# A change to a kernel

A Trainium2 kernel in raw Bass for eight cores. Each change is traced through the code before it is run; then its result is given, and at the end why.

## The inputs

From the reference program:

~~~python
D_MODEL = 1024
BATCH = 32
SEQ = 2048
DEPTH = 1
N_META = 16
D_CONV = D_MODEL
CONV_WIDTH = 3
GLA_HEADS = 4
DK = D_MODEL // 2
DV = D_MODEL
HEAD_K = DK // GLA_HEADS
HEAD_V = DV // GLA_HEADS
GATE_RANK = 16
GATE_NORMALIZER = 16.0
CHUNK = 64
EPS = 1e-6
IN_SPLITS = (D_CONV, D_CONV, D_CONV, D_CONV, DK, DK, DV, DV, GATE_RANK, GATE_RANK, D_MODEL, D_MODEL)
N_IN = sum(IN_SPLITS)
kernel_name = "hybrid_gated_shortconv_bigla_block"
def setup_inputs(seed: int = 0) -> dict:
    key = jax.random.key(seed)
    ks = jax.random.split(key, 16)
    nrm = lambda k, shape, scale: jax.random.normal(k, shape, jnp.float32) * scale
    return {
        "x": nrm(ks[0], (BATCH, SEQ, D_MODEL), 1.0),
        "meta_tokens": nrm(ks[1], (N_META, D_MODEL), 1.0),
        "norm_pre": 1.0 + nrm(ks[2], (DEPTH, D_MODEL), 0.05),
        "w_in": nrm(ks[3], (DEPTH, D_MODEL, N_IN), D_MODEL ** -0.5),
        "conv_w": nrm(ks[4], (DEPTH, CONV_WIDTH, D_CONV), CONV_WIDTH ** -0.5),
        "w_gate_fwd": nrm(ks[5], (DEPTH, GATE_RANK, DK), GATE_RANK ** -0.5),
        "b_gate_fwd": nrm(ks[6], (DEPTH, DK), 0.1),
        "w_gate_bwd": nrm(ks[7], (DEPTH, GATE_RANK, DK), GATE_RANK ** -0.5),
        "b_gate_bwd": nrm(ks[8], (DEPTH, DK), 0.1),
        "gla_norm": 1.0 + nrm(ks[9], (DEPTH, HEAD_V), 0.05),
        "w_out_conv": nrm(ks[10], (DEPTH, D_CONV, D_MODEL), D_CONV ** -0.5),
        "w_out_gla": nrm(ks[11], (DEPTH, DV, D_MODEL), DV ** -0.5),
        "w_merge_out": nrm(ks[12], (DEPTH, D_MODEL, D_MODEL), D_MODEL ** -0.5),
        "norm_post": 1.0 + nrm(ks[13], (DEPTH, D_MODEL), 0.05),
    }
~~~

## The kernel

This version passes the check below. Parts that the changes do not touch are left out, as marked.

~~~python
import numpy as np
import ml_dtypes
from contextlib import ExitStack
import concourse.bass as bass
import concourse.mybir as mybir
from concourse.bass_utils import run_bass_kernel_spmd
F32 = mybir.dt.float32
BF16 = mybir.dt.bfloat16
U16 = mybir.dt.uint16
AF = mybir.ActivationFunctionType
ALU = mybir.AluOpType
N_CORES = 8
D = 1024
SEQ = 2048
EPS = 1e-6
KB = 1024
# ... lines 17 to 48 left out
class Gauge:
    def __init__(self, name):
        self.name, self.waits, self.us, self.nbytes, self.func = name, [], 0.0, 0, None
    def wait_ge(self, unit, value):
        self.waits.append(unit)
    def follows(self, *unit):
        self.waits.append(unit)
    def then_inc(self, sem, n):
        return self
# ... lines 58 to 68 left out
        elif func in (AF.Silu, AF.Tanh):
# ... lines 70 to 76 left out
    def tensor_tensor(self, out, in0, in1, op):
        if op == ALU.pow:
            return self.spend(0.6)
        return self._two(out, in0, in1)
# ... lines 81 to 92 left out
    def dma_start(self, out, in_, transpose=False):
        n = cols(in_) * in_.shape[0]
        self.nbytes += n * (4 if in_.dtype == F32 else 2) * (2 if transpose else 1)
        return self.spend(1.1 if transpose else 1.0 if self.name == "pool" else 0.06)
class Plan:
# ... lines 98 to 101 left out
        self.engine, self.place, self.bank, self.before = {}, {}, {}, {}
    def add(self, unit, engines, rank):
        self.units.append((unit, engines, rank))
    def make(self, gauge_of):
        end, due, cands = {}, {}, {e: [] for e in self.order}
        after, missing, users = {}, {}, {}
        info = {}
        known = {u for u, _, _ in self.units}
        for seq, (u, engines, rank) in enumerate(self.units):
            g = {e: gauge_of(e, u) for e in engines}
            first = g[engines[0]]
            for w in first.waits:
                assert w in known, (u, w)
            after[u] = list(dict.fromkeys(first.waits))
# ... lines 116 to 221 left out
class Waiter:
    def __init__(self, e):
        self.e, self.seen = e, {}
    def wait_ge(self, sem, value):
        if self.seen.get(sem.name, 0) < value:
            self.e.wait_ge(sem, value)
            self.seen[sem.name] = value
    def follows(self, *unit):
        pass
def build_program(NB):
    nc = bass.Bass("TRN2", target_bir_lowering=False, dynamic_dma_scratch_size=2048)
    def din(name, shape, dt=F32):
        return nc.dram_tensor(name, list(shape), dt, kind="ExternalInput").ap()
    x_d = din("x", [NB, SEQ, D])
# ... lines 236 to 247 left out
    y_d = nc.dram_tensor("y", [NB, SEQ, D], F32, kind="ExternalOutput").ap()
# ... lines 249 to 260 left out
    def at(region, off, n, dt=BF16, p=(0, 128)):
        size = 4 if dt == F32 else 2
        ap = REG[region][p[0]:p[1], off // 2:(off + n * size) // 2]
        return ap if dt == BF16 else ap.bitcast(dt)
    gpre = sb("gpre", [128, D], F32)
    gpost = sb("gpost", [128, D], F32)
# ... lines 267 to 282 left out
    CONST = {"gbias": (gbias[:], gbias_d), "gpre": (gpre[:], gpre_d), "ident": (ident[:], ident_d),
             "smask": (smask[:], smask_d), "convw": (convw[:], convw_d), "maskb": (maskb[:], maskb_d),
             "glag": (glag[:], glag_d), "gpost": (gpost[:], gpost_d)}
# ... lines 286 to 291 left out
    def x_buf(b, i):
        if b == 0:
            return i, (at("onT", i * 4096, 1024, F32) if i < 8 else at("GR", (i - 8) * 4096, 1024, F32)), False
# ... lines 295 to 302 left out
    def us_buf(b, i):
        if b == 0:
            n = i % 4
            return at("ycX", n * 2048, 1024) if n < 2 else at("ycT", (4 + n) * 2048, 1024)
# ... lines 307 to 309 left out
    def stat_of(kind, n):
        base = {"x": 0, "o": 64, "y": 96, "m": 128}[kind]
        return stat[:, base + n * 4:base + n * 4 + 4]
    LO_SLOT = (2, 0, 2, 0)
    def slot(s, h):
        return (1 if h else LO_SLOT[s]) * 16 * KB
    def kin(s, h, d, a=0, n=1024):
        return at("GR", slot(s, h) + d * 2048 + a * 2, n)
    def qin(s, h, d, a=0, n=1024):
        return at("GR", slot(s, h) + 4096 + d * 2048 + a * 2, n)
    def vbuf(s, h, i, n=256):
        return at("GR", slot(s, h) + 8192 + i * 512, n)
    def sf(s, h, i):
        return at("GR", slot(s, h) + 12288 + i * 512, 256)
# ... lines 324 to 333 left out
    def ktb(t, a, n):
        return at("KT", KB + t * 512 + a * 2, n)
    def tf(t):
        return at("TF", t * KB, 256, F32)
    def tb(t):
        return at("TB", t * KB, 256, F32)
# ... lines 340 to 347 left out
    def rs_buf(i):
        return at("CS", 15 * KB, 512) if i else at("OX", 0, 512)
    def yc(hh, j, t, n):
        return at("ycX" if hh and j < 2 else "ycT", j * 2048 + t * 2, n)
    def acc(g, i, s):
        return at("CS", (0 if g < 2 else 8192) + (i * 2 + s) * 2048, 512, F32)
    def quarter(hh, g, i, s):
# ... lines 355 to 358 left out
        if (i, s) == (0, 1):
            return at("KT", 0, 512, F32) if hh else at("W1", 0, 512, F32)
        return at("ON", 0, 512, F32) if hh else at("W1", 2048, 512, F32)
    def sum_buf(b, hh, what, n, c, m=512):
        if what == "u":
            return at("GR", 32 * KB + "T1 T2 T3 T4".split().index(n) * 4096 + c * 1024, m)
        region = "AT" if what == "y" else "OS" if b or hh else "GR"
        return at(region, "T1 T2 T4".split().index(n) * 4096 + c * 1024, m)
    def view(hh, what, c, s):
        if what == "u":
            return strips("uT", 2048, c, hh * 1024 + s * 512)
        if what == "o":
            return strips("onT", 2048, c, hh * 1024 + s * 512)
        return strips("ycX" if hh and c < 2 else "ycT", 1024, c, s * 512)
    def mT(d, a, n):
# ... lines 374 to 383 stand in the diff
    e1m = at("MT", 288, 16, F32)
    kinm = at("MT", 352, 16)
# ... lines 386 to 392 left out
    def wsrc(t, blk):
        off, n = BLK_OFF[blk]
        return t[off // 256:(off + 128 * n) // 256, :].rearrange("(p a) n -> p (a n)", p=128)
    LOADS = {"W1": [], "W2": [], "WV": []}
    LOADED = {}
    PRIOR = {"W1": [], "W2": [], "WV": []}
    def reserve(pool, key, blk, kind, off, size, ends, first):
        n = len(LOADS[pool])
        LOADED[key] = n
        before = []
        covered = set()
        for m in range(n - 1, -1, -1):
            o, z = LOADS[pool][m][2:4]
            mine = {x for x in range(max(off, o), min(off + size, o + z), 512)} - covered
            if mine:
                before.append(m)
                covered |= mine
        PRIOR[pool].append(before)
        LOADS[pool].append((blk, kind, off, size, first, ends))
# ... lines 412 to 415 left out
    ring = {"W1": 0, "c": 0}
    def reserve_c(key, blk, ends, first):
# ... lines 418 to 452 stand in the diff
            reserve_conv(b, 1, j, ("cc", "cx"))
            if j > 2:
# ... lines 455 to 458 left out
    def where(key):
        return "W1" if key[0] in ("k", "q", "lr") or (key[0] == "r" and key[2] >= 6) else "W2"
    def w_ap(key, a, n):
        pool = where(key)
        return at(pool, LOADS[pool][LOADED[key]][2] + a * 2, n)
    def w_load(key):
        pool = where(key)
        return "wl", pool, LOADED[key]
# ... lines 467 to 473 stand in the diff
        return "s6", b, hh, 2, 3, "m3"
    def y_last(b, hh):
        return "s6", b, hh, 1, 3, "m3"
    def o_last(b, hh):
        return "s6", b, hh, 3, 3, "m3"
    def half_before(b, s, h):
        return (b, s, 0) if h else (b, s - 1, 1) if s else (b - 1, 3, 1)
    def slot_free(b, s, h):
# ... lines 482 to 487 left out
        if h or s:
            return [("t7", b - 1, 1, 7)]
        return [u_last(b - 1, 1)]
# ... lines 491 to 495 left out
    def banks_of(u):
        if u[0] == "s6":
            return 1 if u[5] in ("m1", "m2", "m5") else 0
        return {"t7": 2, "g": 2, "mst": 1}.get(u[0], 1)
    def freed_by(u):
        k = u[0]
        if k == "s6":
            b, hh, g, p, m = u[1:]
            return {"m1": fin(b, hh, g, p, 1, 0), "m2": ("fo", b, hh, g, p, 0, 0), "m5": ("fo", b, hh, g, p, 0, 1)}[m]
# ... lines 505 to 510 left out
        return ({"mtr": "mev", "mlr": "mle", "mg": "mgx", "mk": "mke", "mktr": "mkt", "mv": "mve", "mst": "mse",
                 "lr": "lre", "g": "gx", "k": "ke", "q": "qe", "v": "ve", "S": "cpp", "O": "nm", "r": "rsl",
                 "cc": "cca", "cx": "cxm", "z": "zs", "cb": "cbm", "t7": "sc7"}[k],) + u[1:]
    plan = Plan(banks_of, freed_by)
    book = {"sems": None}
    def signal(u):
# ... lines 517 to 527 left out
        if k == "wl":
            _, kind, off, _, first, _ = LOADS[u[1]][u[2]]
            return "wl", u[1], kind, off, "cast" if first else "load"
        if k == "wb":
            return "wb", u[1], LOADS[u[1]][u[2]][2]
        if k == "pl":
            return "pl", u[1] % 2
# ... lines 535 to 541 stand in the diff
            return k, "sp"
        if k[0] == "m":
            return "meta", plan.engine.get(u)
# ... lines 545 to 549 left out
    DMAS = ("x", "ft", "bt", "ox", "wl", "wb", "pl", "ps", "ldx", "yst", "const", "woc", "wo", "tfi", "sms", "xm", "cwg")
    def done(*u):
        if book["sems"] is None:
            return u, 0
        return book["sems"][signal(u)], book["value"][u]
    def sig(*u):
        if book["sems"] is None:
            return None, 0
        return book["sems"][signal(u)], 16 if u[0] in DMAS or signal(u)[:2] == ("st", "d") else 1
# ... lines 559 to 562 left out
    def pair(*u):
        return psp[plan.bank[u][0] // 2 if u in plan.bank else 0]
# ... lines 565 to 567 left out
    def tensor_program(e, q, order):
# ... lines 569 to 575 left out
        for u in order:
# ... lines 577 to 627 left out
            elif kind == "lr":
# ... lines 629 to 631 left out
                if b:
                    q.follows("s6", b - 1, 1, 3, 3, "m7")
                for k in range(8):
                    for blk in range(2):
                        for d in range(2):
                            po = 64 * blk + 32 * d
                            last = e.matmul(bank(*u)[po:po + 16, 0:512], lhsT=w_ap(("lr", b, 0), k * 32 + d * 16, 16),
                                            rhs=uT(k, h * 1024 + blk * 512, 512), start=k == 0, stop=k == 7)
# ... lines 640 to 651 left out
            elif kind in ("k", "q"):
                b, s, h, blk = a
# ... lines 654 to 660 left out
                project(bank(*u), (kind, b, s), h * 1024 + blk * 512, 512).then_inc(*sig(*u))
# ... lines 662 to 713 left out
            elif kind == "O":
# ... lines 715 to 718 left out
                for z in range(2):
                    i = n1 - z
                    out = bank(*u)[:, z * 256:(z + 1) * 256]
                    first = n == 0 and z == 0
# ... lines 723 to 756 left out
            elif kind == "s6":
# ... lines 758 to 760 left out
                key, part, what = {"m1": ("a", 2, "B11"), "m2": ("a", 3, "B21"), "m5": ("a", 1, "T1"), "m6": ("a", 0, "T2"),
# ... lines 762 to 772 left out
                if what[0] == "T":
                    for c in (0, 1):
                        q.wait_ge(*done("t" + src, b, hh, c, "T1 T3 T2 T4".split().index(what)))
# ... lines 776 to 792 left out
            elif kind == "t7":
                b, hh, il = a
                for z in range(4):
                    q.wait_ge(*done("wo", b, z))
                for p in range(4):
                    for i in range(2):
                        q.wait_ge(*done("ad", b, hh, p, i, il // 4))
# ... lines 800 to 804 left out
    def copy_to(e, out, in_, scale=None):
# ... lines 806 to 810 left out
        return e.tensor_scalar(out=out, in0=in_, scalar1=scale, scalar2=1.0 if on_pool else None, op0=ALU.mult,
                               op1=ALU.mult if on_pool else ALU.bypass)
    def evacuate(e, q, u):
# ... lines 814 to 819 left out
        elif kind == "lre":
            b, h = a
            q.wait_ge(*done("lr", b, h))
            if b:
                q.wait_ge(*done(*fin(b - 1, 1, 2, 3, 0, 1)))
# ... lines 825 to 827 left out
        elif kind in ("ke", "qe"):
            b, s, h, blk = a
            me = "k" if kind == "ke" else "q"
            q.wait_ge(*done(me, b, s, h, blk))
# ... lines 832 to 834 left out
            elif b:
                q.wait_ge(*done(*y_last(b - 1, 1)))
                for i in (6, 7):
                    q.wait_ge(*done("st", b, i))
            out = kraw(blk * 512, 512) if me == "k" else qraw(blk * 512, 512)
            copy_to(e, out, bank(me, b, s, h, blk)[:, 0:512], None if me == "k" else 128.0 ** -0.5).then_inc(*sig(*u))
# ... lines 841 to 868 left out
        elif kind in ("tu", "ty", "to"):
            b, hh, c, n = a
            what, c2 = kind[1], 2 * c
            if n == 0 and kind == "tu":
# ... lines 873 to 875 left out
                if hh:
                    for i in (6, 7):
                        q.wait_ge(*done("yst", b, 0, i))
                else:
                    q.wait_ge(*done("O", b, 2, 7))
            elif n == 0 and kind == "ty":
# ... lines 882 to 884 left out
                if hh:
                    q.wait_ge(*done(*y_last(b, 0)))
# ... lines 887 to 893 left out
            elif n == 0:
# ... lines 895 to 897 left out
                if hh:
                    q.wait_ge(*done(*o_last(b, 0)))
                    if not b:
# ... lines 901 to 907 stand in the diff
            else:
                q.wait_ge(*done(kind, b, hh, c, n - 1))
# ... lines 910 to 912 left out
            def two(name):
                if name == "T3" and what != "u":
                    return view(hh, what, c2, 1)
                return sum_buf(b, hh, what, name, c2, 1024).rearrange("p (c t) -> p c t", c=2)
            if n == 0:
                out, x, y, op = two("T1"), view(hh, what, c2, 1), view(hh, what, c2, 0), ALU.subtract
            elif n == 1:
                out, x, y, op = two("T3"), view(hh, what, c2 + 4, 1), view(hh, what, c2, 1), ALU.subtract
            elif n == 2:
                out, x, y, op = two("T2"), two("T3"), view(hh, what, c2, 0), ALU.add
            else:
                out, x, y, op = two("T4"), view(hh, what, c2 + 4, 0), two("T2"), ALU.subtract
            e.tensor_tensor(out=out, in0=x, in1=y, op=op).then_inc(*sig(*u))
        elif kind == "ad7":
# ... lines 927 to 933 stand in the diff
                q.wait_ge(*done("pl", n))
                if n >= (1 if n > NX else 2):
# ... lines 936 to 948 left out
    def prep_raw(n, i, m=1):
        return at("OS", n % 2 * 4096 + i * 1024, 256 * m, F32)
    def prep_out(n, i, m=1):
        return at("ycX", i * 512, 256 * m) if n % 2 and n < NX else at("OS", 8192 + i * 512, 256 * m)
    CUTS = (((0, 342), (342, 342), (684, 341)), ((0, 512), (512, 512)))
    def scalar_program(e, q, order):
        halves = []
        for u in order:
            kind, a = u[0], u[1:]
            if kind in ("sa", "msq"):
                if kind == "sa":
# ... lines 960 to 967 left out
                    else:
                        q.wait_ge(*done(*y_last(b - 1, int(i >= 8))))
                    out, acc_ = split(us_buf(b, i), two), stat_of("x", i)[:, 0:1]
                else:
                    q.wait_ge(*done("xm"))
                    src, out, acc_ = metax, metau, stat_of("m", 0)[0:16, 0:1]
# ... lines 974 to 988 left out
            elif kind == "mgk":
# ... lines 990 to 995 left out
                e.activation(out=stat_of("m", 1 + s)[:, 0:1], in_=e1m[:, 15:16], func=AF.Exp, scale=-1.0 / 16.0).then_inc(*sig(*u))
# ... lines 997 to 1002 left out
            elif kind == "gx":
# ... lines 1004 to 1009 left out
                elif b:
                    for i in (4, 5):
                        q.wait_ge(*done("sc", b, i))
                    q.wait_ge(*done(*y_last(b - 1, 1)))
                e.activation(out=e1(d), in_=pair("g", b, s, h, d)[:, :], func=AF.Exp, bias=ngb[:, 2 * s + d:2 * s + d + 1],
# ... lines 1015 to 1018 left out
            elif kind == "ek":
# ... lines 1020 to 1028 left out
                ends = e1(d)[:, 0:1024:128] if d else e1(d)[:, 127:1024:128]
                e.activation(out=dcol[:, (s % 2) * 2 + h, d, :], in_=ends, func=AF.Exp, scale=-1.0 / 16.0).then_inc(*sig(*u))
# ... lines 1031 to 1096 left out
            elif kind == "sn":
                b, hh, g, p, i, s = a
                me = (b, hh, g, p)
                q.wait_ge(*done("s6", *me, {(0, 0): "m1", (0, 1): "m6", (1, 1): "m7"}[(i, s)]))
                quarter_free(q, b, hh, g, p, i, s)
                e.activation(out=quarter(hh, g, i, s), in_=bank("s6", *me, "m1"), func=AF.Copy).then_inc(*sig(*u))
            elif kind == "th":
                b, hh, g, p, i, s = a
                me = (b, hh, g, p)
                if (i, s) == (1, 0):
                    q.wait_ge(*done("s6", *me, "m4"))
                    src = bank("s6", *me, "m1")
# ... lines 1109 to 1114 left out
            elif kind == "sq7":
                b, hh, il = a
                q.wait_ge(*done("t7", *a))
                q.wait_ge(*done("be", b, 3, 7, 0))
                if il or hh:
                    q.wait_ge(*done("sq7", b, hh if il else 0, il - 1 if il else 7))
                e.activation(out=at("TB", 0, 1024), in_=pair("t7", *a)[:, :], func=AF.Square, scale=1.0 / 32.0,
                             accum_out=stat_of("y", il)[:, 0:1]).then_inc(*sig(*u))
# ... lines 1123 to 1125 left out
        if hh and j in (2, 3):
# ... lines 1127 to 1150 left out
    def quarter_free(q, b, hh, g, p, i, s):
# ... lines 1152 to 1155 left out
        if g == pair_[1]:
            q.wait_ge(*done(*fin(b, hh, pair_[0], p, i, s)))
        elif p:
            q.wait_ge(*done(*fin(b, hh, pair_[1], p - 1, i, s)))
        elif g in GATE:
# ... lines 1161 to 1163 left out
            if hh:
                q.wait_ge(*done(*fin(b, 0, 2, 3, 0, 1)))
        elif (i, s) == (0, 0):
            if hh:
                q.wait_ge(*done(*fin(b, 0, 3, 3, 0, 0)))
# ... lines 1169 to 1177 left out
                for n in (6, 7):
                    for z in range(2):
                        q.wait_ge(*done("ox", b, 3, n, z))
# ... lines 1181 to 1187 stand in the diff
            return e.scalar_tensor_tensor(out=out, in0=in0, scalar=scalar, in1=in1, op0=op0, op1=op1)
        for u in order:
            kind, a = u[0], u[1:]
            if kind == "ngb":
                q.wait_ge(*done("const", "gbias"))
                e.tensor_scalar(out=ngb[:], in0=gbias[:], scalar1=-1.0, scalar2=None, op0=ALU.mult, op1=ALU.bypass).then_inc(*sig(*u))
            elif kind == "sc":
# ... lines 1195 to 1200 left out
                scaled(split(us_buf(b, i), two), src, stat_of("x", i)[:, 2:3], split(gpre[:], two), ALU.mult, ALU.mult).then_inc(*sig(*u))
            elif kind == "msc":
                q.wait_ge(*done("mrs"))
                q.wait_ge(*done("const", "gpre"))
                scaled(metau, metax, stat_of("m", 0)[0:16, 2:3], gpre[0:16, :], ALU.mult, ALU.mult).then_inc(*sig(*u))
# ... lines 1206 to 1208 left out
            elif kind == "mgs":
# ... lines 1210 to 1212 left out
                e.tensor_tensor_scan(out=e1m, data0=smask[:, 0:16], data1=e1m, initial=0.0, op0=ALU.mult, op1=ALU.add).then_inc(*sig(*u))
# ... lines 1214 to 1219 left out
            elif kind == "mkin":
# ... lines 1221 to 1223 left out
                e.tensor_tensor(out=kinm, in0=krm, in1=kinm, op=ALU.mult).then_inc(*sig(*u))
# ... lines 1225 to 1230 left out
            elif kind == "mse":
# ... lines 1232 to 1236 left out
                e.tensor_scalar(out=tf(1), in0=bank("mst", s)[:, 0:256], scalar1=stat_of("m", 1 + s)[:, 0:1], scalar2=None,
                                op0=ALU.mult, op1=ALU.bypass).then_inc(*sig(*u))
            elif kind == "scan":
# ... lines 1240 to 1243 left out
                e.tensor_tensor_scan(out=row, data0=smask[:], data1=row, initial=0.0, op0=ALU.mult, op1=ALU.add).then_inc(*sig(*u))
            elif kind in ("km", "qm"):
# ... lines 1246 to 1248 left out
                for blk in range(2):
                    q.wait_ge(*done("ke" if k else "qe", b, s, h, blk))
                out = (kin if k else qin)(s, h, d)
                e.tensor_tensor(out=out, in0=out, in1=kraw() if k else qraw(), op=ALU.mult).then_inc(*sig(*u))
            elif kind == "fs":
# ... lines 1254 to 1262 left out
                else:
# ... lines 1264 to 1268 left out
                    scaled(tf(t % 2), tf((t + 1) % 2), dc(s, (t - 1) // 8, 0, (t - 1) % 8), add, ALU.mult, ALU.add).then_inc(*sig(*u))
            elif kind == "bs":
# ... lines 1271 to 1282 left out
                else:
# ... lines 1284 to 1292 left out
                    scaled(tb((t + 1) % 2), tb(t % 2), dc(s, ph, 1, pn1 - p % 2), add, ALU.mult, ALU.add).then_inc(*sig(*u))
# ... lines 1294 to 1298 left out
            elif kind == "nm":
# ... lines 1300 to 1306 left out
                if s == 0 and n < 2 and b:
                    q.wait_ge(*done(*fin(b - 1, 1, 3, 3, 1, 1)))
                for z in range(2):
                    last = scaled(at("ON", n % 2 * KB + (1 - z) * 512, 256), bank("O", b, s, n)[:, z * 256:(z + 1) * 256],
                                  stat_of("o", n)[:, 2 + z:3 + z], glag[:], ALU.mult, ALU.mult)
                last.then_inc(*sig(*u))
            elif kind == "rm":
# ... lines 1314 to 1318 left out
                e.tensor_tensor(out=onT(j, n * 512, 512), in0=onT(j, n * 512, 512), in1=rs_buf(n % 2), op=ALU.mult).then_inc(*sig(*u))
            elif kind == "cxm":
# ... lines 1321 to 1332 left out
                last = e.tensor_tensor(out=pv(j, 1 + c, n), in0=bank("cx", *a)[:, 0:n], in1=ccb(hh, p, n), op=ALU.mult)
                if b == 0 and hh == 0 and p == 2:
                    last = e.tensor_tensor(out=pmeta[:, j:j + 1], in0=bank("cx", *a)[:, n:n + 1], in1=ccb(hh, p, n + 1)[:, n:n + 1], op=ALU.mult)
                last.then_inc(*sig(*u))
            elif kind in ("t0", "t2"):
# ... lines 1338 to 1344 left out
                scaled(tcb(n), pv(j, x + n * 512, 512), convw[:, j, x:x + 1], tcb(n), ALU.mult, ALU.add).then_inc(*sig(*u))
            elif kind == "cbm":
# ... lines 1347 to 1351 left out
                        q.wait_ge(*done("st", b, i))
                    if not b:
                        q.wait_ge(*done("ps", 17))
# ... lines 1355 to 1366 stand in the diff
                e.tensor_tensor(out=yc(hh, j, n * 512, 512), in0=bank("cb", *a)[:, 0:512], in1=tcb(n), op=ALU.mult).then_inc(*sig(*u))
            elif kind == "fo":
                b, hh, g, p, i, s = a
                me = (b, hh, g, p)
                q.wait_ge(*done("s6", *me, {(0, 0): "m2", (1, 1): "m5", (0, 1): "m3"}[(i, s)]))
                q.wait_ge(*done("sn", *a))
                src = bank("s6", *me, "m2" if (i, s) == (0, 0) else "m5")
                e.tensor_tensor(out=quarter(hh, g, i, s), in0=src, in1=quarter(hh, g, i, s), op=ALU.add).then_inc(*sig(*u))
            elif kind == "si":
                b, hh, g, p, i, s = a
                me = (b, hh, g, p)
                if (i, s) == (1, 0):
                    q.wait_ge(*done("s6", *me, "m4"))
                    src = bank("s6", *me, "m1")
# ... lines 1381 to 1383 left out
                q.wait_ge(*done("th", b, hh, g - 1, p, i, s))
                scaled(acc(g, i, s), acc(g, i, s), 1.0, src, ALU.add, ALU.mult).then_inc(*sig(*u))
            elif kind == "sc7":
# ... lines 1387 to 1397 stand in the diff
        q.wait_ge(*done("fs", b, s - 1, 1, 6))
        q.wait_ge(*done("fe", b, s - 1, 1, 6))
        q.wait_ge(*done("fe", b, s - 1, 1, 7))
    def gpsimd_program(e, q, order):
        halves = []
        def rsqrt(u, out, in_, eps, n, np_=128):
            e.tensor_scalar(out=out, in0=in_, scalar1=eps, scalar2=1.0, op0=ALU.add, op1=ALU.mult).then_inc(*halfway("pool"))
# ... lines 1405 to 1408 left out
        for u in order:
# ... lines 1410 to 1414 left out
            elif kind == "wl":
                pool, n = a
                load_free(q, pool, n)
                if n == 0 or n == LOADED["v", 0, 0]:
                    q.follows("sa", 0, 1 if pool == "W1" else 2 if n else 3)
                e.dma_start(out=w_whole(pool, n), in_=wsrc(w_d, LOADS[pool][n][0])).then_inc(*sig(*u))
            elif kind == "woc":
                d, = a
                q.follows("z", 0, 0, d, 1)
                off = BLK_OFF["wo", 0][0] // 256
                part = [t[off:off + 128 * 32, :].rearrange("(p a) n -> p a n", p=128)[:, 4 * d:4 * d + 4, :] for t in (wsc_d, w_d)]
                e.dma_start(out=part[0], in_=part[1]).then_inc(*sig(*u))
            elif kind in ("sb", "mrs"):
                q.wait_ge(*done("cst"))
                if kind == "sb":
                    q.wait_ge(*done("sa", *a))
                    ms = stat_of("x", a[1])
                    rsqrt(u, ms[:, 2:3], ms[:, 0:1], EPS, 1)
                else:
                    q.wait_ge(*done("msq"))
                    ms = stat_of("m", 0)
                    rsqrt(u, ms[0:16, 2:3], ms[0:16, 0:1], EPS, 1, 16)
            elif kind == "rs":
                q.wait_ge(*done("sq", *a))
                ms = stat_of("o", a[2])
                rsqrt(u, ms[:, 2:4], ms[:, 0:2], EPS, 2)
            elif kind == "rs7":
                q.wait_ge(*done("sq7", *a))
                ms = stat_of("y", a[2])
# ... lines 1444 to 1462 left out
            elif kind == "zm":
# ... lines 1464 to 1466 left out
                e.tensor_tensor(out=tcb(n), in0=tcb(n), in1=szb(n), op=ALU.mult).then_inc(*sig(*u))
            elif kind == "ad":
# ... lines 1469 to 1473 left out
                else:
                    q.wait_ge(*done("t7", b, 0, 7))
# ... lines 1476 to 1489 left out
                else:
                    q.wait_ge(*done("pc3", n))
                    e.tensor_tensor(out=prep_out(n, 6), in0=prep_raw(n, 1), in1=prep_raw(n, 2), op=ALU.subtract).then_inc(*sig(*u))
# ... lines 1493 to 1501 stand in the diff
            kind, a = u[0], u[1:]
            if kind == "const":
# ... lines 1504 to 1506 left out
                elif a[0] == "gpost":
# ... lines 1508 to 1512 left out
            elif kind == "x":
                b, i = a
                n, dst, two = x_buf(b, i)
                src = x_d[b, i * 128:(i + 1) * 128, :]
# ... lines 1517 to 1521 left out
                else:
                    q.follows("z", b - 1, 1, 3, 0)
                    q.wait_ge(*done(*(o_last(b - 1, 0) if n < 4 else y_last(b - 1, 0))))
                e.dma_start(out=dst, in_=split(src, two)).then_inc(*sig(*u))
            elif kind == "st":
                b, i = a
                q.wait_ge(*done("sc", b, i))
                if b:
                    q.wait_ge(*done(*u_last(b - 1, int(i >= 8))))
                dst = REG["uT"][:, :].rearrange("p (k t) -> p k t", k=8)[:, :, i * 128:(i + 1) * 128]
                e.dma_start(out=dst, in_=us_buf(b, i), transpose=True).then_inc(*sig(*u))
            elif kind == "wl":
                pool, n = a
                blk, what = LOADS[pool][n][:2]
                load_free(q, pool, n)
                if what in "ab":
                    g, p = blk
                    x = (p * 4 + g) * 2
                    for z in range(2):
                        q.wait_ge(*done("ps", x + z))
# ... lines 1542 to 1552 stand in the diff
                q.wait_ge(*done("wl", pool, n))
                e.dma_start(out=wsrc(wsc_d, LOADS[pool][n][0]), in_=w_whole(pool, n)).then_inc(*sig(*u))
            elif kind == "wo":
# ... lines 1556 to 1559 left out
                if not b:
                    q.wait_ge(*done(*o_last(0, 0)))
                e.dma_start(out=at("GR", z * 4096, 2048), in_=wsrc(wsc_d, ("wo", 0))[:, z * 2048:(z + 1) * 2048]).then_inc(*sig(*u))
# ... lines 1563 to 1582 left out
            elif kind == "tfi":
# ... lines 1584 to 1587 left out
                else:
                    q.wait_ge(*done(*fin(b - 1, 1, 3, 3, 0, 0)))
                e.dma_start(out=tf(1), in_=smeta_d[s]).then_inc(*sig(*u))
            elif kind == "ft":
# ... lines 1592 to 1598 left out
                if b and not s and not h:
                    q.wait_ge(*done(*fin(b - 1, 1, 3, 3, 0, 1)))
                dst = ktf(g if b else 0, 0, 512)
                e.dma_start(out=dst.rearrange("p (c t) -> p c t", t=128), in_=kin(s, h, 0, g * 512, 512), transpose=True).then_inc(*sig(*u))
            elif kind == "bt":
# ... lines 1604 to 1609 left out
                if b and not s and n < 2:
                    q.wait_ge(*done(*fin(b - 1, 1, 3, 3, 0, 1)))
# ... lines 1612 to 1614 left out
            elif kind == "ox":
# ... lines 1616 to 1618 left out
                if b:
                    q.wait_ge(*done(*o_last(b - 1, 1)))
                t = int(n < 4) * 1024 + (6 - 2 * (n % 4) + z) * 128
                full = REG["onT"][:, :].rearrange("p (k t) -> p k t", t=2048)
# ... lines 1623 to 1641 stand in the diff
    PE, ACT, DVE, POOL, SP = ("pe",), ("act",), ("dve",), ("pool",), ("sp",)
    AD, VP, AVP = ("act", "dve"), ("dve", "pool"), ("act", "dve", "pool")
    (R_META, R_FT, R_BT, R_OX, R_O, R_EV, R_B, R_NM, R_RS, R_T7, R_SUM, R_CONV, R_X, R_F2, R_F1, R_PREP, R_D1, R_D2) = range(18)
# ... lines 1645 to 1684 left out
    def add_heads(b):
        for s in range(4):
            for h in range(2):
# ... lines 1688 to 1702 left out
                for k in ("k", "q"):
                    for blk in range(2):
                        add(PE, R_D1, k, b, s, h, blk)
                        add(AD, R_EV, k + "e", b, s, h, blk)
# ... lines 1707 to 1742 left out
    def add_dense(rank, u):
# ... lines 1744 to 1760 left out
        elif kind == "t7":
            b, hh, il = u[1:]
            add(SP, R_T7, "ldx", b, hh, il)
            add(ACT, R_EV, "sq7", b, hh, il)
            add(POOL, R_T7, "rs7", b, hh, il)
            add(DVE, R_EV, "sc7", b, hh, il)
            add(VP, R_T7, "ad7", b, hh, il)
            add(SP, R_T7, "yst", b, hh, il)
    def conv_units(b, convs, with_r):
        out = []
        for i, (hh, j) in enumerate(convs):
# ... lines 1772 to 1780 left out
    def add_stage6(b, hh):
# ... lines 1782 to 1792 left out
        for p in range(4):
            for g in range(4):
                line += [(g, p, m) for m in ("m1", "m2", "m5", "m6")]
                if old:
                    line += [old + ("m4",), old + ("m3",)]
                line.append((g, p, "m7"))
                old = (g, p)
        line += [old + ("m4",), old + ("m3",)]
# ... lines 1801 to 1803 left out
        for g, p, m in line:
            u = ("s6", b, hh, g, p, m)
            if not hh and (g, p) == (0, 0) and m in ("m6", "m7"):
# ... lines 1807 to 1810 left out
            if not hh and (g, p) == (3, 3) and m in ("m4", "m3"):
                add_dense(R_D2, ("cc", b, 1, 2, int(m == "m3")))
# ... lines 1813 to 1818 left out
            elif m == "m6":
                add(ACT, R_EV, "sn", *me, 0, 1)
                add(ACT if g in GATE else DVE, R_EV, *fin(*me, 0, 0))
            elif m == "m7":
                add(ACT, R_EV, "sn", *me, 1, 1)
                add(DVE, R_EV, "fo", *me, 1, 1)
                add(ACT if g in GATE else DVE, R_EV, *fin(*me, 1, 1))
            elif m == "m3":
                add(DVE, R_EV, "fo", *me, 0, 1)
                add(ACT if g in GATE else DVE, R_EV, *fin(*me, 1, 0))
                add(ACT if g in GATE else DVE, R_EV, *fin(*me, 0, 1))
# ... lines 1830 to 1840 left out
    for c in ("smask", "convw", "maskb", "glag", "gpost"):
        add(SP, R_X, "const", c)
    add(DVE, R_META, "ngb")
    add_stage0(0)
    plan.units = [v for i, v in enumerate(plan.units) if v[0] != ("x", 0, 0) or i < 2]
    add_meta()
# ... lines 1847 to 1853 stand in the diff
        add(("act", "pool"), R_PREP, "pc0", n)
        for k in ("pc1", "pc2", "pc3", "pc4"):
            add(POOL, R_PREP, k, n)
# ... lines 1857 to 1860 left out
    for b in range(NB):
        for z in range(4):
            add(SP, R_X, "wo", b, z)
        add_heads(b)
        first = [(0, j) for j in range(8)] + [(1, 0), (1, 1)]
        for c in first + [(1, j) for j in range(2, 8)]:
            add_conv(b, *c)
        for u in conv_units(b, first, True):
# ... lines 1869 to 1872 left out
        t7 = [("t7", b, 0, il) for il in range(8)]
        for n, u in enumerate(conv_units(b, [(1, j) for j in range(2, 8)], False)):
            if t7 and (n % 4 == 3 if b else n > 13 and n % 3 == 2):
                add_dense(R_D2, t7.pop(0))
            if u[:1] + u[2:4] != ("cc", 1, 2):
                add_dense(R_D2, u)
        for u in t7:
            add_dense(R_D2, u)
        add_stage6(b, 1)
        for il in range(8):
            add_dense(R_D2, ("t7", b, 1, il))
# ... lines 1884 to 1889 left out
    value = {}
    for engine in ("pe", "act", "dve", "pool", "sp"):
        for u in plan.order[engine]:
            s = signal(u)
            each = 32 if u[0] == "ps" else 16 if u[0] in DMAS or s[:2] == ("st", "d") else 1
            count[s] = count.get(s, 0) + each
            value[u] = count[s]
# ... lines 1897 to 1902 stand in the diff
    with nc.Block() as block:
        @block.tensor
        def _(e):
# ... lines 1906 to 1916 left out
        def _(e):
            q = Waiter(e)
            sync_program(e, q, plan.order["sp"])
            for b in range(NB):
                for hh in range(2):
                    for il in range(8):
                        q.wait_ge(*done("yst", b, hh, il))
    es.close()
    return nc, plan
def _blocks(w_in, w_o):
    cols = {"cb": C_CB, "cc": C_CC, "cx": C_CX, "z": C_CZ, "k": C_K, "q": C_Q, "r": C_R}
    out = np.empty((W_TOTAL,), np.float32)
    for g in GROUPS:
        for (name, j) in g:
# ... lines 1931 to 1935 left out
            elif name == "wo":
# ... lines 1937 to 1981 left out
def kernel(**inputs):
    NB = inputs["x"].shape[0] // N_CORES
# ... lines 1984 to 1990 left out
~~~

## The check

Each version is built for the chip and then run in the instruction-level simulator with its race detector on. The run must end, and the outputs must be finite and agree with the reference within bounds. A version can fail by a data race, a semaphore race, a deadlock, NaN or inf, wrong values, a read of memory that it has not written, or a refusal by the build. The simulator fills memory that was never written with NaN and refuses most reads of bytes that still belong to an earlier tile. The race detector takes semaphore waits and drains, with what follows from them, as order. Queue order serves between TensorE's matmuls and transposes, except in the row-tile case below; on another engine it does not order a compute instruction's write after an earlier compute instruction's read, whatever the distance. It also counts as data races, when nothing orders them, two engines on one PSUM bank and 32-partition quadrant, reads included; two matmuls from different row tiles of one tiling mode into one bank and quadrant; and two Pool instructions in which different Q7 cores both read or both write the same 16 partitions, the cores being counted from each operand's start partition. A wait on an engine's compute instruction covers its earlier compute instructions. Most reads of SBUF or PSUM bytes last written under another tensor's name are refused, padding included.

## Change 1, to the kernel above

~~~diff
--- before.py
+++ after.py
@@ -374,10 +374,13 @@
         return at("GR", 16 * KB + d * 2048 + a * 2, n)
     def wo_ap(d, a, n):
         return at("GR", d * 2048 + a * 2, n)
-    def xres(hh, i):
+    NXR, NY = (2, 4), (2, 3)
+    def xres(hh, il):
+        i = il % NXR[hh]
         return at("ycT", i * 4096, 1024, F32) if hh else at("GR", 32 * KB + i * 4096, 1024, F32)
-    def yout(hh, i):
-        return at("ycT", 8192 + i * 4096, 1024, F32) if hh else at("GR", 40 * KB + i * 4096, 1024, F32)
+    def yout(hh, il):
+        i = il % NY[hh]
+        return at("OS", i * 4096, 1024, F32) if hh else at("GR", 40 * KB + i * 4096, 1024, F32)
     metax = at("CS", 0, 1024, F32, (0, 16))
     metau = at("CS", 4096, 1024, BF16, (0, 16))
     lrm = at("MT", 256, 16, BF16, (0, 16))
@@ -418,35 +421,37 @@
         i = ring["c"] % 5
         ring["c"] += 1
         reserve("W2", key, blk, "c", i * 2048, 2048, ends, first)
+    def use(n):
+        return n + 1 if n < 2 else 0
     def reserve_conv(b, hh, j, part):
         ends = {"cc": ("cc", b, hh, j, last_piece(hh)), "cx": ("cx", b, hh, j, last_piece(hh)),
                 "z": ("z", b, hh, j, 1), "cb": ("cb", b, hh, j, 1)}
         for n in part:
-            reserve_c((n, b, hh, j), (n, j), ends[n], b == 0 and hh == 0)
+            reserve_c((n, b, hh, j), (n, j), ends[n], 2 * int(b == 0 and hh == 0))
     def reserve_groups(b, hh):
         for p in range(4):
             for g in range(4):
                 x = group_no(g, p)
-                reserve("W2", ("a", b, hh, g, p), (g, p), "a", 10 * KB if x % 2 else 0, 4096, ("s6", b, hh, g, p, "m6"), False)
-                reserve("W2", ("b", b, hh, g, p), (g, p), "b", 7168 if x % 2 else 4096, 3072, ("s6", b, hh, g, p, "m3"), False)
+                reserve("W2", ("a", b, hh, g, p), (g, p), "a", 10 * KB if x % 2 else 0, 4096, ("s6", b, hh, g, p, "m6"), 0)
+                reserve("W2", ("b", b, hh, g, p), (g, p), "b", 7168 if x % 2 else 4096, 3072, ("s6", b, hh, g, p, "m3"), 0)
     for b in range(NB):
         for n, (what, s) in enumerate([("k", 0), ("q", 0), ("lr", 0), ("k", 1), ("q", 1), ("k", 2), ("q", 2), ("k", 3), ("q", 3)]):
             ends = ("lr", b, 1) if what == "lr" else (what, b, s, 1, 1)
-            reserve("W1", (what, b, s), (what, s), "c", n % 3 * 2048, 2048, ends, b == 0)
+            reserve("W1", (what, b, s), (what, s), "c", n % 3 * 2048, 2048, ends, use(b))
         for j in (6, 7):
-            reserve("W1", ("r", b, j), ("r", j), "c", 4096, 2048, ("r", b, j, 3), b == 0)
+            reserve("W1", ("r", b, j), ("r", j), "c", 4096, 2048, ("r", b, j, 3), use(b))
         convs = [(0, j) for j in range(8)] + [(1, 0), (1, 1)]
         ring["c"] = 4
         for i, (hh, j) in enumerate(convs):
             reserve_conv(b, hh, j, ("cc", "cx"))
             if i > 3:
-                reserve_c(("r", b, i - 4), ("r", i - 4), ("r", b, i - 4, 3), b == 0)
+                reserve_c(("r", b, i - 4), ("r", i - 4), ("r", b, i - 4, 3), use(b))
             if i:
                 reserve_conv(b, *convs[i - 1], ("cb",))
             reserve_conv(b, hh, j, ("z",))
         reserve_conv(b, 1, 1, ("cb",))
         for s in range(4):
-            reserve("W2", ("v", b, s), ("v", s), "v", 10 * KB, 4096, ("v", b, s, 1, 3), b == 0)
+            reserve("W2", ("v", b, s), ("v", s), "v", 10 * KB, 4096, ("v", b, s, 1, 3), use(b))
         reserve_groups(b, 0)
         ring["c"] = 1
         for j in range(2, 8):
@@ -467,7 +472,7 @@
     def w_whole(pool, n):
         blk, kind, off, size, _, _ = LOADS[pool][n]
         return at(pool, off, size // 2 if kind in "ab" else BLK_OFF[blk][1])
-    FIRST = {LOADS[p][n][0]: (p, n) for p in ("W1", "W2") for n in range(len(LOADS[p])) if LOADS[p][n][4]}
+    KEPT = {LOADS[p][n][0]: (p, n) for p in ("W1", "W2") for n in range(len(LOADS[p])) if LOADS[p][n][4] == 2}
     def fin(b, hh, g, p, i, s):
         return ("th" if g in GATE else "si", b, hh, g, p, i, s)
     def u_last(b, hh):
@@ -535,7 +540,7 @@
         if k == "ps":
             return "ps", u[1] % 2 if u[1] < NX else 0
         if k in ("ldx", "yst"):
-            return k, u[3] % 2
+            return k, u[3] % (NXR if k == "ldx" else NY)[u[2]]
         if k == "const":
             return ("const", "tables") if u[1] in TABLES else u
         if k in ("sms", "xm"):
@@ -901,7 +906,8 @@
                         for m in (28, 29, 30, 31):
                             q.wait_ge(*done("ps", m))
                 elif b:
-                    q.wait_ge(*done(*o_last(b - 1, 1)))
+                    for i in (5, 6, 7):
+                        q.wait_ge(*done("yst", b - 1, 1, i))
                 else:
                     q.wait_ge(*done("O", b, 3, 7))
                     q.wait_ge(*done("sc", b, 15))
@@ -927,7 +933,7 @@
             b, hh, il = a
             q.wait_ge(*done("sc7", b, hh, il))
             q.wait_ge(*done("ldx", b, hh, il))
-            e.tensor_tensor(out=yout(hh, il % 2), in0=yout(hh, il % 2), in1=xres(hh, il % 2), op=ALU.add).then_inc(*sig(*u))
+            e.tensor_tensor(out=yout(hh, il), in0=yout(hh, il), in1=xres(hh, il), op=ALU.add).then_inc(*sig(*u))
         elif kind in ("pc0", "pc5"):
             n, = a
             if kind == "pc0":
@@ -1181,7 +1187,7 @@
         else:
             for key in (("q", b, 2), ("k", b, 3)):
                 q.wait_ge(*done(*key, 1, 1))
-                if not b:
+                if b == 1:
                     q.wait_ge(*done("wb", "W1", LOADED[key]))
     def vector_program(e, q, order):
         def scaled(out, in0, scalar, in1, op0, op1):
@@ -1355,12 +1361,7 @@
                 elif hh:
                     q.wait_ge(*done(*y_last(b, 0)))
                 elif b:
-                    if j < 4:
-                        for i in (6, 7):
-                            q.wait_ge(*done("ad7", b - 1, 1, i))
-                    else:
-                        for i in (6, 7):
-                            q.wait_ge(*done("yst", b - 1, 1, i))
+                    q.wait_ge(*done("ad7", b - 1, 1, 4 + j // 2))
                 elif j >= 6:
                     for i in range(8, 16):
                         q.wait_ge(*done("st", 0, i))
@@ -1387,11 +1388,13 @@
                 b, hh, il = a
                 q.wait_ge(*done("rs7", *a))
                 q.wait_ge(*done("const", "gpost"))
-                if il >= 2:
-                    q.wait_ge(*done("yst", b, hh, il - 2))
+                if il >= NY[hh]:
+                    q.wait_ge(*done("yst", b, hh, il - NY[hh]))
                 else:
-                    q.wait_ge(*done(*(y_last(b, 1) if hh else u_last(b, 0))))
-                scaled(yout(hh, il % 2), pair("t7", *a)[:, :], stat_of("y", il)[:, 1:2], gpost[:], ALU.mult, ALU.mult).then_inc(*sig(*u))
+                    if hh and il < 2:
+                        q.wait_ge(*done("yst", b, 0, 6 + il))
+                    q.wait_ge(*done(*(o_last(b, 1) if hh else u_last(b, 0))))
+                scaled(yout(hh, il), pair("t7", *a)[:, :], stat_of("y", il)[:, 1:2], gpost[:], ALU.mult, ALU.mult).then_inc(*sig(*u))
             else:
                 evacuate(e, q, u)
     def state_free(q, b, s):
@@ -1493,9 +1496,12 @@
             else:
                 evacuate(e, q, u)
     def load_free(q, pool, n):
+        if pool == "W1" and n % 11 < 2 and n > 10:
+            q.wait_ge(*done(*fin(n // 11 - 1, 0, 3, 3, 0, 1)))
+            q.wait_ge(*done(*fin(n // 11 - 1, 0, 3, 3, 1, 1)))
         for m in PRIOR[pool][n]:
             q.wait_ge(*done(*LOADS[pool][m][5]))
-            if LOADS[pool][m][4]:
+            if LOADS[pool][m][4] == 2:
                 q.wait_ge(*done("wb", pool, m))
     def sync_program(e, q, order):
         for u in order:
@@ -1542,11 +1548,7 @@
                     lo, hi = (0, 2048) if what == "a" else (2048, 3584)
                     e.dma_start(out=w_whole(pool, n), in_=wst_d[g * 4 + p, :, lo:hi]).then_inc(*sig(*u))
                 else:
-                    q.wait_ge(*done("wb", *FIRST[blk]))
-                    if pool == "W1" and n % 11 < 2:
-                        bb = n // 11 - 1
-                        q.wait_ge(*done(*fin(bb, 0, 3, 3, 0, 1)))
-                        q.wait_ge(*done(*fin(bb, 0, 3, 3, 1, 1)))
+                    q.wait_ge(*done("wb", *KEPT[blk]))
                     e.dma_start(out=w_whole(pool, n), in_=wsrc(wsc_d, blk)).then_inc(*sig(*u))
             elif kind == "wb":
                 pool, n = a
@@ -1623,19 +1625,21 @@
                 e.dma_start(out=full[:, s * 2:s * 2 + 2, t:t + 128], in_=at("ON", n % 2 * KB + z * 512, 256), transpose=True).then_inc(*sig(*u))
             elif kind == "ldx":
                 b, hh, il = a
-                if il >= 2:
-                    q.wait_ge(*done("ad7", b, hh, il - 2))
+                if il >= NXR[hh]:
+                    q.wait_ge(*done("ad7", b, hh, il - NXR[hh]))
                 else:
                     q.wait_ge(*done(*(y_last(b, 1) if hh else u_last(b, 0))))
-                    if hh or b:
-                        q.wait_ge(*done("ad7", b - 1 + hh, 1 - hh, 6 + il))
+                    if hh and il < 2:
+                        q.wait_ge(*done("ad7", b, 0, 6 + il))
+                    elif b:
+                        q.wait_ge(*done("ad7", b - 1, 1, 4 + il))
                 i = hh * 8 + il
-                e.dma_start(out=xres(hh, il % 2), in_=x_d[b, i * 128:(i + 1) * 128, :]).then_inc(*sig(*u))
+                e.dma_start(out=xres(hh, il), in_=x_d[b, i * 128:(i + 1) * 128, :]).then_inc(*sig(*u))
             elif kind == "yst":
                 b, hh, il = a
                 q.wait_ge(*done("ad7", *a))
                 i = hh * 8 + il
-                e.dma_start(out=y_d[b, i * 128:(i + 1) * 128, :], in_=yout(hh, il % 2)).then_inc(*sig(*u))
+                e.dma_start(out=y_d[b, i * 128:(i + 1) * 128, :], in_=yout(hh, il)).then_inc(*sig(*u))
             else:
                 assert False, u
     PROGRAM = {"pe": tensor_program, "act": scalar_program, "dve": vector_program, "pool": gpsimd_program, "sp": sync_program}
@@ -1847,7 +1851,7 @@
     for pool in ("W1", "W2"):
         for n, (_, _, _, _, first, _) in enumerate(LOADS[pool]):
             add(POOL if first else SP, R_LOAD, "wl", pool, n)
-            if first:
+            if first == 2:
                 add(SP, R_LOAD, "wb", pool, n)
     for n in range(32):
         add(SP, R_PREP, "pl", n)
@@ -1897,6 +1901,8 @@
     for u in value:
         if u[0] == "const":
             value[u] = count[signal(u)]
+        elif u[0] == "wo":
+            value[u] = 64 * (u[1] + 1)
     names = list(count) + [("halfway", "pool"), ("halfway", "act")]
     sems = {s: es.enter_context(nc.semaphore("s_" + "_".join(str(x) for x in s))) for s in names}
     book["sems"], book["value"] = sems, value
~~~

### Trace

1. The hunks, in order.
 - `xres`/`yout`: the second half gets four x slots (ycT, 0 to 16 KiB) and three y slots (OS, 0 to 12 KiB). The first half keeps two of each in GR.
 - `use(n)`: load flag 1 for b=0, 2 for b=1, then 0. It is applied to k, q, lr, r and v. Conv loads get 2 for b=0, hh=0. Groups get 0.
 - `KEPT` replaces `FIRST`, keeping only flag 2.
 - Semaphores ldx and yst are indexed by `il % NXR[hh]` and `il % NY[hh]`.
 - The "to" sums for b>0 wait on yst 5, 6, 7 of b-1.
 - `ad7` indices change.
 - The W1 quarter guard waits on wb for b==1.
 - `cbm` waits on `ad7(b-1,1,4+j//2)`.
 - `sc7` has new waits.
 - `load_free` takes over the W1 fin waits and waits on wb only for flag 2.
 - SP load, ldx and yst follow suit. wb units exist only for flag 2.
 - wo values become 64*(b+1).

2. Bounds. `yc` reaches j=7, 7*2048+2048 = 16 KiB in ycT, and xres slot 3 ends at 4*4096 = 16 KiB. For OS, `sum_buf` places T4 at 8192 with two c-pairs up to 12 KiB, and yout slot 2 ends at 12 KiB. Both fit. The operands are fp32 SBUF, which Vector, Pool and DMA may use.

3. OS takeover. Can `sc7(b,1,0)` write OS while the o sums are still read? It waits on `o_last(b,1)`, that is `("s6",b,1,3,3,"m3")`, the last entry of `line` (`line += [old + ("m4",), old + ("m3",)]`). The Trainium skill's TensorE page says matmuls complete in program order, so earlier reads of the sums are finished. il=0,1,2 take that wait. il=3 waits on yst(b,1,0), il=5 on yst 2, il=7 on yst 4. Slots 0,1,2,0,1,2,0,1 are each stored before reuse. Closed.

4. OS handed back. For b+1, `to` at n=0 waits on yst(b,1,5), (6), (7), in slots 2, 0, 1. These are the last users. The removed `o_last(b-1,1)` is implied: yst 5 follows sc7 5, which waits on yst 2, which follows sc7 2, which waits on o_last. Could another tensor enter OS earlier? `prep_raw` and `prep_out` are for b=0 and are guarded by ps 28 to 31 in the printed lines. The printed waits of "sa" (`y_last`) and "x" (`o_last(b-1,0)`) could not free OS, since the second half's o sums occupied it until `o_last(b-1,1)` already. The exact b>0 `us_buf` and `x_buf` lines are left out.

5. ycT. ldx(b,1,il) for il<4 waits on `y_last(b,1)`, so the y strips are no longer read. il=4 waits on ad7 0, il=7 on ad7 3. Then conv of b+1: `yc(0,j)` lies at j*2048, slot j//2, whose last reader is il=4+j//2. j=0 gives ad7 4, j=3 gives ad7 5, j=7 gives ad7 7. The wait names exactly those, and yout no longer lives there, so the dropped yst wait has no subject. The old layout occupied the same 16 KiB. Closed.

6. ldx semaphores.
 - ldx(b,1,0) shares number 0 with ldx(b,0,6), and waits on ad7(b,0,6), which waited on that load.
 - il=1 likewise through ad7(b,0,7).
 - il=2 and 3 use numbers 2 and 3. For b>0, `elif b` waits on ad7(b-1,1,6) and (7), the last users.
 - ldx(b,0,0) waits on ad7(b-1,1,4), the last user of number 0. il=1 waits on ad7 5, the last user of number 1.
 - No two loads share a semaphore in flight.

7. yst semaphores.
 - yst(b,1,0) and (1,1) follow sc7 waits on yst(b,0,6) and (7).
 - yst(b,1,2) on number 2 follows yst(b-1,1,5) through `to` and the stage-6 matmuls.
 - yst(b,0,0) and (0,1) follow yst(b-1,1,6) and (7): t7 waits for the `ad` units of its own half (`il // 4`), which rest on stage 6, which rests on `to`.
 - The tu(b,1) wait on yst(b,0,6) precedes yst(b,1,0) by the same chain. Closed.

8. Weight loads. b=0 k/q/lr/r/v are cast on Pool and not kept. b=1 casts again and wb copies to `wsc_d`. b=2 loads through `KEPT[blk]`.
 - W1 slots: b=0 n=6 (q2) is at 0. n=11 has it as prior with flag 1, so it waits on the matmul only, and no wb reads it. n=14 has prior 11 with flag 2 and waits on wb 11 before overwriting.
 - wb 14 waits on wl 14, so the shared wb semaphore has one increment at a time.
 - First-half conv loads of b=0 keep flag 2, and hh=1 loads in b=0 find them in KEPT. wo comes through `woc`, unchanged.
 - Group loads over v of b=1 wait on wb by the same rule.

9. W1 as quarter storage. Quarters at W1 0 and 2048 overlie q2 (n%3=0) and k3 (n%3=1). The guard waits on both matmuls, and for b==1 on their wb, the only batch that has one. For b=0 the wb unit does not exist, so keeping the old test would break `assert w in known`; it was changed. The next batch's k0 and q0 (n%11<2, n>10) wait on both fins in `load_free`, now reached by the Pool cast path too. Closed.

10. Casting on Pool in b=1. Is the form legal? The DMA page allows a dtype cast only from GpSimd, and `add(POOL if first else SP, ...)` sends every flagged load there. The cast semaphores are separate from the load ones by `"cast" if first else "load"`. A second cast into a slot waits on the consumer of the first. The planner orders units from the recorded waits, which include these. Its body is left out, but nothing printed forms a cycle.

11. wo. Four DMAs of 16 per batch give 64 if all z share one semaphore, and t7 waits on every z, so 64*(b+1) is the full count. If the signal were per z, the count would reach only 16*(b+1) and t7 would hang. The `signal` line for wo is left out. On a shared semaphore the value is right: the DMA page says only the full count means that the data landed, and the next batch's wo overwrites GR only after use.

12. Forecast. The buffer rings, handovers, load flags and guards agree in every printed line. The riskiest new access is sc7 writing OS, closed by `o_last(b,1)` on entry and by yst 5, 6, 7 on exit. The remaining exposure is the unseen wo signal (a hang) and unseen uses of OS. A pass is expected.

Verdict before the run: it passes the check (chance of passing: 77 in 100).

### Result

The version passed the check. It also gave the right result on a Trainium2 chip.

## Why change 1 passed

A near version failed with a semaphore race:

~~~text
SemaphoreRace: PE (I-4003) waits for semaphore $231 s_wo_sp >= 16, which can be met by SP (I-37169) (incremented it to 16) and also by SP (I-37178) (incremented it to 64): on hardware the wait may pass after either.
~~~

From that version to this one:

~~~diff
--- before.py
+++ after.py
@@ -428,5 +428,5 @@
                 "z": ("z", b, hh, j, 1), "cb": ("cb", b, hh, j, 1)}
         for n in part:
-            reserve_c((n, b, hh, j), (n, j), ends[n], use(b * 2 + hh))
+            reserve_c((n, b, hh, j), (n, j), ends[n], 2 * int(b == 0 and hh == 0))
     def reserve_groups(b, hh):
         for p in range(4):
@@ -1497,4 +1497,7 @@
                 evacuate(e, q, u)
     def load_free(q, pool, n):
+        if pool == "W1" and n % 11 < 2 and n > 10:
+            q.wait_ge(*done(*fin(n // 11 - 1, 0, 3, 3, 0, 1)))
+            q.wait_ge(*done(*fin(n // 11 - 1, 0, 3, 3, 1, 1)))
         for m in PRIOR[pool][n]:
             q.wait_ge(*done(*LOADS[pool][m][5]))
@@ -1547,8 +1550,4 @@
                 else:
                     q.wait_ge(*done("wb", *KEPT[blk]))
-                    if pool == "W1" and n % 11 < 2:
-                        bb = n // 11 - 1
-                        q.wait_ge(*done(*fin(bb, 0, 3, 3, 0, 1)))
-                        q.wait_ge(*done(*fin(bb, 0, 3, 3, 1, 1)))
                     e.dma_start(out=w_whole(pool, n), in_=wsrc(wsc_d, blk)).then_inc(*sig(*u))
             elif kind == "wb":
@@ -1903,4 +1902,6 @@
         if u[0] == "const":
             value[u] = count[signal(u)]
+        elif u[0] == "wo":
+            value[u] = 64 * (u[1] + 1)
     names = list(count) + [("halfway", "pool"), ("halfway", "act")]
     sems = {s: es.enter_context(nc.semaphore("s_" + "_".join(str(x) for x in s))) for s in names}
~~~

The easiest place to break was the four `wo` loads. The near version shows this: "PE (I-4003) waits for semaphore $231 s_wo_sp >= 16", met by SP I-37169, which brings the count to 16, or by I-37178, which brings it to 64. The name carries no load number, so the four loads of a batch share one semaphore. `t7` waits per load (`for z in range(4): q.wait_ge(*done("wo", b, z))`), and the first of those waits asked for 16.

For DMAs in flight together on one semaphore, the checker's rule is that an increment which a wait does not count must be ordered after the wait or after the increments that it counts. The DMA page gives the reason for loads in flight together: an intermediate count does not say whose bytes landed.

The line `value[u] = 64 * (u[1] + 1)` makes each wait ask for the batch's full total. `Waiter` then emits one wait and skips the other three.

The kernel before change 1 lacks that line and passed. The printed lines do not show what ordered its loads.

Besides this, `load_free` now holds the Pool casts of batch 1's first `k` and `q` blocks (`n % 11 < 2`) behind both `fin` units. The near version had that wait only on the SP path. The near version also flagged the conv loads with `use(b * 2 + hh)`. Neither difference is named by the message, and whether either alone fails is not run.

The new rings close as well: `sc7` enters `OS` after `o_last(b, 1)`, and `to` waits on `yst` 5, 6 and 7.

The trace in hindsight. The forecast was right. Step 11 decided it, but only in part: it found the full count of 64 right and did not say that a first wait of 16 can be a race. Step 11 rested on left-out lines for the `wo` signal and for "overwrites GR only after use". The message settles the first doubt: `s_wo_sp` names no single load and reaches 64, so all four loads share it and no hang follows. Step 10 rested on the planner's left-out body; the build and run settle that no deadlock arose. Step 4's open uses of `OS` met no race in this run. Steps 3 to 9 give sound reasons for the rings and weight loads.

To carry over. When several DMAs in flight share one semaphore, check that every wait on it asks for the total of all of them, not an intermediate count, unless the increments that it does not count are ordered after the wait or after those that it counts. When a load moves to another engine, check that its waits move with it.
